# A change to a kernel

A Trainium2 kernel in raw Bass. Each change is traced through the code before it is run; then its result is given, and at the end why.

## The inputs

From the reference program:

~~~python
D_MODEL = 1024
BATCH = 1
SEQ = 128
DEPTH = 2
DEC_BATCH = 1
DEC_SEQ = 1024
PAST_LEN = 128
GRID_W = 64
HEAD_DIM = 64
ROPE_PAIRS = HEAD_DIM // 4
ROPE_THETA = 10000.0
Q_BLOCK = 128
EPS = 1e-6
DA_HEADS = 4
DA_VDIM = 2 * HEAD_DIM
DA_QK_W = DA_HEADS * 2 * HEAD_DIM
DA_W = DA_HEADS * DA_VDIM
ML_HEADS = 4
ML_DIM = 128
ML_W = ML_HEADS * ML_DIM
ML_CHUNK = 128
N_GATES = 2 * 2 * ML_HEADS
EVEN_WIDTHS = (DA_QK_W, DA_QK_W, DA_W, ML_W, ML_W, ML_W, ML_W, N_GATES)
EVEN_IN = 2 * DA_QK_W + DA_W + 4 * ML_W + N_GATES
MIX_W = DA_W + ML_W
GQA_Q_HEADS = 16
GQA_KV_HEADS = 4
GQA_GROUP = GQA_Q_HEADS // GQA_KV_HEADS
ODD_WIDTHS = (GQA_Q_HEADS * HEAD_DIM, GQA_KV_HEADS * HEAD_DIM, GQA_KV_HEADS * HEAD_DIM)
ODD_IN = (GQA_Q_HEADS + 2 * GQA_KV_HEADS) * HEAD_DIM
D_FF = -(-8 * D_MODEL // (3 * 256)) * 256
N_EVEN = (DEPTH + 1) // 2
N_ODD = DEPTH // 2
F32 = jnp.float32
kernel_name = 'hybrid_flow_diffattn_mlstm_gqa_step'
~~~

The reference program's inputs, by name, type and shape:

~~~text
x_prompt: float32 [1, 128, 1024]
x_sample: float32 [1, 1024, 1024]
c: float32 [1, 1024]
cache_da_k: float32 [1, 1, 128, 4, 2, 64]
cache_da_v: float32 [1, 1, 128, 4, 128]
state_mlstm_C: float32 [1, 1, 2, 4, 128, 128]
state_mlstm_n: float32 [1, 1, 2, 4, 128]
state_mlstm_m: float32 [1, 1, 2, 4]
cache_gqa_k: float32 [1, 1, 128, 4, 64]
cache_gqa_v: float32 [1, 1, 128, 4, 64]
c_ctx: float32 [1024]
norm1: float32 [2, 1024]
norm2: float32 [2, 1024]
w_mod: float32 [2, 1024, 6144]
b_mod: float32 [2, 6144]
w_in_even: float32 [1, 1024, 3600]
b_gate_even: float32 [1, 2, 2, 4]
qk_gain_even: float32 [1, 2, 2, 64]
lam_even: float32 [1, 4, 64]
da_norm_even: float32 [1, 128]
ml_norm_even: float32 [1, 128]
w_out_even: float32 [1, 1024, 1024]
w_in_odd: float32 [1, 1024, 1536]
qk_gain_odd: float32 [1, 2, 64]
w_out_odd: float32 [1, 1024, 1024]
w_ffn_in: float32 [2, 1024, 5632]
w_ffn_out: float32 [2, 2816, 1024]
~~~

## The kernel

This version passes the check below. Parts that the changes do not touch are left out, as marked.

~~~python
from contextlib import ExitStack
import numpy as np
import concourse.bass as bass
from concourse import mybir
F32 = mybir.dt.float32
F32R = mybir.dt.float32r
ACT = mybir.ActivationFunctionType
ALU = mybir.AluOpType
AX = mybir.AxisListType
P = 128
D = 1024
KB = D // P
NT = 9
# ... lines 14 to 25 left out
ML_D = 128
AUG = ML_D + 1
# ... lines 28 to 39 left out
class Link:
    def __init__(self, eng, sem, base=0):
        self.eng, self.sem, self.base, self.n = eng, sem, base, 0
    def __call__(self, ins):
        ins.then_inc(self.sem, 1)
        self.n += 1
        self.eng.wait_ge(self.sem, self.base + self.n)
class Program:
# ... lines 48 to 90 left out
    def load_parameters(self):
# ... lines 92 to 94 left out
        with ExitStack() as s:
# ... lines 96 to 98 left out
            with nc.Block() as block:
# ... lines 100 to 109 left out
                def _(dve):
# ... lines 111 to 113 left out
                    link(nc.vector.tensor_reduce(dots[:], prod[:], AX.X, ALU.add))
# ... lines 115 to 117 left out
                    link(nc.vector.tensor_scalar(self.map_weight[:, 1:2], self.map_weight[:, 1:2], -LAM_INIT, None, ALU.add))
# ... lines 119 to 123 left out
    def modulation(self):
# ... lines 125 to 130 left out
        with ExitStack() as s:
# ... lines 132 to 139 left out
            def over_chunks(eng, body):
                for layer in range(2):
                    for c in range(2):
                        body(layer, c, c, layer > 0)
                    with eng.Fori(1, MOD_CHUNKS // 2) as r:
                        for c in range(2):
                            body(layer, r * 2 + c, c, True)
            with nc.Block() as block:
                @block.sync
                def _(sync):
                    def body(layer, c, parity, again):
                        for h in range(2):
                            n = (layer * MOD_CHUNKS + c) * 2 + h
                            slot = 2 * parity + h
                            if again:
                                sync.wait_ge(w_lo_done, n - 3)
                            sync.dma_start(raw[:, slot], w_mod[layer, c, h]).then_inc(loaded[slot], 16)
# ... lines 157 to 159 left out
                    def body(layer, c, parity, again):
                        chunk = layer * MOD_CHUNKS + c
                        for h in range(2):
                            slot = 2 * parity + h
                            act.wait_ge(loaded[slot], (c - parity) * 8 + (layer * (MOD_CHUNKS // 2) + 1) * 16)
                            if again:
                                act.wait_ge(product, chunk - 1)
                            nc.scalar.activation(hi[:, slot], raw[:, slot], ACT.Copy).then_inc(w_hi_done, 1)
                    over_chunks(act, body)
                @block.vector
                def _(dve):
# ... lines 171 to 174 left out
                    def body(layer, c, parity, again):
                        chunk = layer * MOD_CHUNKS + c
                        for h in range(2):
                            slot = 2 * parity + h
                            dve.wait_ge(w_hi_done, chunk * 2 + h + 1)
                            nc.vector.tensor_tensor(lo[:, slot], raw[:, slot], hi[:, slot].bitcast(F32), ALU.subtract).then_inc(w_lo_done, 1)
                        if not (isinstance(c, int) and c == 0):
                            read_row(chunk - 1, 1 - parity, again)
# ... lines 183 to 187 left out
                    for layer in range(2):
                        for c in range(2):
                            body(layer, c, c, layer > 0)
                        with dve.Fori(1, MOD_CHUNKS // 2) as r:
# ... lines 192 to 197 left out
                        link(nc.vector.tensor_tensor(mod[:], acc[:, :, 0:2], bias[:, :, None].broadcast_to([P, 48, 2]), ALU.add))
                        nc.vector.tensor_tensor(mod[:], acc[:, :, 2:4], mod[:], ALU.add).then_inc(acc_read, 1)
                        dve.wait_ge(acc_read, layer + 1)
                        for which, name in ((0, "norm1"), (1, "norm2")):
                            gain = self.par(name)[:, layer * KB:(layer + 1) * KB]
                            scale = mod[:, 24 * which + 8:24 * which + 16, :]
                            link(nc.vector.scalar_tensor_tensor(out=self.norm_scale[layer][which][:], in0=scale, scalar=1.0,
                                                                in1=gain[:, :, None].broadcast_to([P, KB, 2]),
                                                                op0=ALU.add, op1=ALU.mult))
                @block.tensor
                def _(pe):
                    pe.wait_ge(split, 2)
                    def turn(chunk, c, parity):
# ... lines 211 to 215 left out
                    def body(layer, c, parity, again):
                        chunk = layer * MOD_CHUNKS + c
                        if again:
                            pe.wait_ge(row_read, chunk - 1)
                        for k in range(KB):
                            if k % 4 == 0:
                                pe.wait_ge(w_lo_done, chunk * 2 + k // 4 + 1)
                            slot, cols = 2 * parity + k // 4, slice((k % 4) * 512, (k % 4 + 1) * 512)
                            for part in ((hi, lo) if k == 0 else (lo, hi)):
                                if part is hi:
                                    mm = nc.tensor.matmul(rbank[:, parity], cond[:, k], hi[:, slot, cols], start=(k == 0), stop=(k == KB - 1))
                                else:
                                    nc.tensor.matmul(rbank[0:2, parity], cond[:, k, 0:2], lo[:, slot, cols], start=False, stop=False,
                                                     skip_group_check=True)
                        mm.then_inc(product, 1)
                        if not (isinstance(c, int) and c == 0):
                            turn(chunk - 1, c - 1, 1 - parity)
                    for layer in range(2):
# ... lines 234 to 237 left out
                        with pe.Fori(1, MOD_CHUNKS // 2) as r:
                            for c in range(2):
                                body(layer, r * 2 + c, c, True)
                        turn((layer + 1) * MOD_CHUNKS - 1, MOD_CHUNKS - 1, 1)
    def norm(self, layer, which):
# ... lines 243 to 245 left out
        first = layer == 0 and which == 0
# ... lines 247 to 249 left out
        loaded = [self.sem(f"x_loaded{t}") for t in range(NT)] if first else []
# ... lines 251 to 255 left out
        with ExitStack() as s:
# ... lines 257 to 261 left out
            with nc.Block() as block:
                @block.sync
                def _(sync):
                    if first:
# ... lines 266 to 271 left out
                def _(act):
                    for t in range(NT):
                        if first:
# ... lines 275 to 288 left out
                def _(dve):
                    dve.wait_ge(squared, NT)
                    nc.vector.tensor_scalar(ss[:], ss[:], 1.0 / D, EPS, ALU.mult, ALU.add).then_inc(rms, 1)
# ... lines 292 to 332 left out
    def project(self, weights, chunks, out=None, residual=None, normed=()):
# ... lines 334 to 344 left out
        def over_chunks(eng, body):
# ... lines 346 to 348 left out
            if chunks // 2 > 1:
                with eng.Fori(1, chunks // 2) as i:
# ... lines 351 to 354 left out
        with ExitStack() as s:
# ... lines 356 to 367 left out
            with nc.Block() as block:
                @block.sync
                def _(sync):
# ... lines 371 to 374 left out
                    if residual is not None:
                        src = self.t["x"] if residual["first"] else self.t["x_kept"]
                        sync.dma_start(self.x[:], src).then_inc(x_back, 16)
                    def body(c, parity, again):
                        last = isinstance(c, int) and c == chunks - 1
                        if not last:
                            for h in range(2):
                                unit = h + 3 - RAW
                                if isinstance(c, int) and c * 2 + unit <= 2:
                                    sync.wait_ge(first_lo, unit)
                                else:
                                    sync.wait_ge(lo_done, (c - 1) * 2 + unit)
                                sync.dma_start(raw[:, h % RAW], weights[c + 1, h]).then_inc(raw_loaded[h % RAW], 16)
                        if out is not None:
                            for t in range(NT):
                                if not (isinstance(c, int) and c < len(normed)):
                                    sync.wait_ge(tile_read, c * NT + t + 1)
                                elif t == 0:
                                    sync.wait_ge(gained, c * NT + 1)
                                else:
                                    sync.wait_ge(roped, c * NL + t)
                                sync.dma_start(out[c, t], ob[:, t]).then_inc(stored[t], 16)
# ... lines 397 to 401 left out
                def _(act):
# ... lines 403 to 408 left out
                    def body(c, parity, again):
                        fixed = isinstance(c, int)
                        if not (fixed and c == chunks - 1):
                            high(c + 1, 1 - parity, not (fixed and c == 0))
                        if fixed and c < len(normed):
                            w = normed[c][0] * HD
                            for t in range(NT):
                                n = c * NT + t
                                act.wait_ge(tile_read, n + 1)
                                if n >= 2:
                                    act.wait_ge(summed, n - 1)
                                nc.scalar.activation(sq[:, n % 2, 0:w], ob[:, t, 0:w], ACT.Square).then_inc(squared, 1)
# ... lines 421 to 423 left out
                def _(pool):
# ... lines 425 to 435 left out
                    def body(c, parity, again):
                        fixed = isinstance(c, int)
                        if not (fixed and c == chunks - 1):
                            low(c + 1, 1 - parity)
                        if fixed and c < len(normed):
                            for t in range(NT):
                                n, heads = c * NT + t, normed[c][0]
                                pool.wait_ge(summed, n + 1)
                                pool.tensor_tensor(rstd[:, n % 2, 0:heads], ss[:, n % 2, 0:heads], self.minus_half[:, 0:heads],
                                                   ALU.pow).then_inc(powed, 1)
                                if t > 0:
                                    gain(c, t - 1)
                            gain(c, NT - 1)
                    over_chunks(pool, body)
                @block.tensor
                def _(pe):
# ... lines 452 to 461 left out
                    def weights_made(c, h):
                        if isinstance(c, int) and c == 0:
# ... lines 464 to 466 left out
                    def body(c, parity, again):
                        def rhs(k):
                            cols = slice((k % 4) * 512, (k % 4 + 1) * 512)
                            return hi[:, parity, k // 4, cols], lo[:, parity, k // 4, cols]
                        for t in range(NT):
                            if t >= 3:
                                pe.wait_ge(tile_read, c * NT + t - 2)
                            elif not (isinstance(c, int) and c == 0):
                                pe.wait_ge(tile_read, c * NT + (t - 2))
                            mm = tile(bank[:, t % 3], t, rhs,
                                      (lambda h: weights_made(c, h)) if t == 0 else None)
                            mm.then_inc(tile_done, 1)
                    over_chunks(pe, body)
                @block.vector
                def _(dve):
# ... lines 482 to 491 left out
                    def sum_squares(c, t):
                        n, heads = c * NT + t, normed[c][0]
                        dve.wait_ge(squared, n + 1)
                        link(nc.vector.tensor_reduce(total[:, 0:heads], sq[:, n % 2, 0:heads * HD].rearrange("p (h d) -> p h d", d=HD),
                                                     AX.X, ALU.add))
                        nc.vector.tensor_scalar(ss[:, n % 2, 0:heads], total[:, 0:heads], 1.0 / HD, EPS, ALU.mult, ALU.add).then_inc(summed, 1)
# ... lines 498 to 503 left out
                    def rotary(c, t):
# ... lines 505 to 519 left out
                        nc.vector.tensor_tensor(x[:, 1], d, e, ALU.add).then_inc(roped, 1)
                    def body(c, parity, again):
                        fresh = isinstance(c, int) and c == 0
                        if isinstance(c, int) and c < len(normed):
# ... lines 524 to 533 left out
                        for t in range(NT):
# ... lines 535 to 537 left out
                            else:
# ... lines 539 to 545 left out
                                nc.vector.tensor_tensor(self.x[:, t, cols], self.x[:, t, cols], ob[:, slot],
                                                        ALU.add).then_inc(gated, 1)
                    over_chunks(dve, body)
    def feed_forward(self, layer, gate_rows):
# ... lines 550 to 559 left out
        def over_groups(eng, body):
            body(0, True, False)
            with eng.Fori(1, GROUPS - 1) as g:
                body(g, False, False)
            body(GROUPS - 1, False, True)
        with ExitStack() as s:
# ... lines 566 to 576 left out
            with nc.Block() as block:
                @block.sync
                def _(sync):
# ... lines 580 to 583 left out
                    def body(g, first, last):
                        for j, (u, nxt) in enumerate(TURN[:2] if last else TURN):
                            sync.wait_ge(lo_done, g * UNITS + (4 + j - RAW + 1))
                            sync.dma_start(raw[:, (4 + j) % RAW], w[layer, g + nxt, u]).then_inc(loaded[(4 + j) % RAW], 16)
# ... lines 588 to 594 left out
                def _(act):
# ... lines 596 to 600 left out
                    def body(g, first, last):
                        def turn(j):
                            u, nxt = TURN[j]
                            if nxt:
                                act.wait_ge(up_sum if u % 2 else gate_sum, g * 2 + u // 2 + 1)
                            elif not first:
                                act.wait_ge(y_sum, g * 18)
                            make(g * (UNITS // RAW) + (4 + j) // RAW + 1, (4 + j) % RAW, u)
                        turn(0)
                        turn(1)
                        for b in range(2):
                            act.wait_ge(gate_sum, g * 2 + b + 1)
                            for n in range(NC3):
                                m = 3 * b + n
                                if m >= NC3 or not first:
                                    act.wait_ge(vec, g * 18 + 3 * (m - NC3) + 3)
                                nc.scalar.activation(sg[:, n], gbank[:, n, 0:TC], ACT.Silu).then_inc(silu_done, 1)
                            if not last:
                                turn(2 + 2 * b)
                                turn(3 + 2 * b)
                    over_groups(act, body)
                @block.gpsimd
                def _(pool):
# ... lines 624 to 626 left out
                    def add(g, m):
                        t, half = m // 2, m % 2
                        pool.wait_ge(y_read, g * 18 + m + 1)
                        cols = slice(half * 512, (half + 1) * 512)
                        pool.tensor_tensor(self.x[:, t, cols], self.x[:, t, cols], y[:, m % YB], ALU.add).then_inc(added, 1)
                    for u in range(4):
                        make(u + 1, u % RAW, u)
                    def body(g, first, last):
                        for j, (u, nxt) in enumerate(TURN[:2] if last else TURN):
                            make(g * UNITS + 4 + j + 1, (4 + j) % RAW, u)
                        for m in range(18):
                            if not first:
                                pool.wait_ge(added, g * 18 + m - 17)
                            add(g, m)
                    over_groups(pool, body)
                @block.tensor
                def _(pe):
# ... lines 644 to 660 left out
                    def body(g, first, last):
                        for b in range(2):
                            if b == 1:
                                gate(g, 1, False)
                            fresh = first and b == 0
                            mm = hidden(ubank, 2 * b + 1, g * UNITS + 2 * b + 2, None if fresh else (vec, g * 18 + 9 * b - 2))
                            mm.then_inc(up_sum, 1)
                        if not last:
                            gate(g + 1, 0, False)
                        pe.wait_ge(vec, g * 18 + 18)
                        pe.wait_ge(lo_done, g * UNITS + 6)
                        for m in range(18):
                            t, half = m // 2, m % 2
                            cols = slice(half * 512, (half + 1) * 512)
                            mine = slice(t * P, (t + 1) * P)
                            if m >= 2 or not first:
                                pe.wait_ge(y_read, g * 18 + m - 1)
                            for b in range(2):
                                nc.tensor.matmul(ybank[:, half], hid_hi[:, b, mine], hi[:, 4 + b, cols], start=(b == 0), stop=False)
                                nc.tensor.matmul(ybank[:, half], hid_hi[:, b, mine], lo[:, 4 + b, cols], start=False, stop=False)
                                mm = nc.tensor.matmul(ybank[:, half], hid_lo[:, b, mine], hi[:, 4 + b, cols], start=False, stop=(b == 1))
                            mm.then_inc(y_sum, 1)
# ... lines 683 to 685 left out
                def _(dve):
                    def body(g, first, last):
                        for b in range(2):
                            for n in range(NC3):
                                m = 3 * b + n
                                cols = slice(n * TC, (n + 1) * TC)
                                dve.wait_ge(up_sum, g * 2 + b + 1)
                                dve.wait_ge(silu_done, g * 6 + m + 1)
                                nc.vector.tensor_tensor(sg[:, n], sg[:, n], ubank[:, n, 0:TC], ALU.mult).then_inc(vec, 1)
                                dve.wait_ge(vec, g * 18 + 3 * m + 1)
                                nc.vector.tensor_copy(hid_hi[:, b, cols], sg[:, n]).then_inc(vec, 1)
                                dve.wait_ge(vec, g * 18 + 3 * m + 2)
                                nc.vector.tensor_tensor(hid_lo[:, b, cols], sg[:, n], hid_hi[:, b, cols].bitcast(F32),
                                                        ALU.subtract).then_inc(vec, 1)
                        for m in range(18):
                            t, half = m // 2, m % 2
                            dve.wait_ge(y_sum, g * 18 + m + 1)
                            if m >= YB or not first:
                                dve.wait_ge(added, g * 18 + m - YB + 1)
                            nc.vector.tensor_tensor(y[:, m % YB], ybank[:, half], gate_rows[:, 0 if t == 0 else 1, half * 512:half * 512 + 512],
                                                    ALU.mult).then_inc(y_read, 1)
# ... lines 707 to 795 left out
    def differential_queries(self, src, keys, values):
# ... lines 797 to 817 left out
        def step_units(t, h, kind):
# ... lines 819 to 827 left out
            else:
                nxt = None if kind == "last" else Unit(t + 1, 0, False)
            return x, back(x), back(back(x)), nxt
        def over_steps(eng, step):
# ... lines 832 to 835 left out
            with eng.Fori(2, NL) as t:
                for h in range(M):
                    step(*step_units(t, h, "latent"))
            for h in range(M):
                step(*step_units(NL, h, "last"))
            step(None, Unit(NL, M - 1, False), Unit(NL, M - 2, False), None)
            step(None, None, Unit(NL, M - 1, False), None)
        with ExitStack() as s2:
# ... lines 844 to 868 left out
            with nc.Block() as block:
                @block.sync
                def _(sync):
                    def load(t, h):
                        heads = src[0, t] if isinstance(t, int) else src[0, bass.ds(t, 1)].rearrange("a p x -> p (a x)")
# ... lines 874 to 878 left out
                    with sync.Fori(1, NT) as t:
# ... lines 880 to 883 left out
                def _(pool):
                    def row_sum(x, m):
# ... lines 886 to 891 left out
                        else:
                            base = x.s + 3 * m
                            pool.tensor_tensor(sum_, parts[:, 0:1], parts[:, 1:2], ALU.add).then_inc(summed, 1)
                            pool.wait_ge(summed, base + 1)
                            pool.tensor_tensor(sum_, sum_, parts[:, 2:3], ALU.add).then_inc(summed, 1)
# ... lines 897 to 921 left out
                def _(pe):
# ... lines 923 to 942 left out
                    def turn(v, i):
# ... lines 944 to 972 left out
                    def score_chunks(x, first, end, nxt):
                        if x is None:
                            return
                        for n in range(first, end):
# ... lines 977 to 980 left out
                    def step(x, v, w, nxt):
                        half = x.chunks if x is not None else 0
                        score_chunks(x, 1, half + 1, nxt)
                        turn(w, 2)
# ... lines 985 to 992 left out
                        turn(v, 0)
                        turn(v, 1)
# ... lines 995 to 1003 left out
                def _(act):
# ... lines 1005 to 1031 left out
                    def tile_hi(t):
                        act.wait_ge(on_turned, t + 1)
                        cols = slice(t * P, (t + 1) * P) if isinstance(t, int) else bass.ds(t * P, P)
# ... lines 1035 to 1053 left out
                def _(dve):
# ... lines 1055 to 1073 left out
                    def mix(v):
# ... lines 1075 to 1077 left out
                        nc.vector.scalar_tensor_tensor(out=first_map[:, v.slot, cols], in0=second_map[:, cols], scalar=total[:, v.slot, 1:2],
                                                       in1=first_map[:, v.slot, cols], op0=ALU.mult, op1=ALU.add).then_inc(mixed, 1)
# ... lines 1080 to 1086 left out
                    def take_output(w):
# ... lines 1088 to 1090 left out
                        nc.vector.tensor_tensor(on[:, w.h], obank[:, 0:P], low_part[:], ALU.add).then_inc(o_read, 1)
                    def mean_squares(t):
                        dve.wait_ge(squared, t + 1)
                        nc.vector.tensor_reduce(st[:, 0], on2[:], AX.X, ALU.add).then_inc(o_reduced, 1)
                        dve.wait_ge(o_reduced, t + 1)
                        nc.vector.tensor_scalar(st[:, 1], st[:, 0], 1.0 / P, EPS, ALU.mult, ALU.add).then_inc(averaged, 1)
                    def tile_lo(t):
                        dve.wait_ge(on_hi, t + 1)
                        cols = slice(t * P, (t + 1) * P) if isinstance(t, int) else bass.ds(t * P, P)
# ... lines 1100 to 1122 left out
    def grouped_queries(self, src, keys, values):
# ... lines 1124 to 1145 left out
        def step_units(t, g, kind):
# ... lines 1147 to 1155 left out
            else:
                nxt = None if kind == "last" else Unit(t + 1, 0, False)
            return x, back(x), back(back(x)), nxt
        def over_steps(eng, step):
# ... lines 1160 to 1163 left out
            with eng.Fori(2, NL) as t:
                for g in range(M):
                    step(*step_units(t, g, "latent"))
            for g in range(M):
                step(*step_units(NL, g, "last"))
            step(None, Unit(NL, M - 1, False), Unit(NL, M - 2, False), None)
            step(None, None, Unit(NL, M - 1, False), None)
        with ExitStack() as s2:
# ... lines 1172 to 1188 left out
            with nc.Block() as block:
                @block.sync
                def _(sync):
                    def load(t, g):
                        heads = src[g // 2, t] if isinstance(t, int) else src[g // 2, bass.ds(t, 1)].rearrange("a p x -> p (a x)")
# ... lines 1194 to 1198 left out
                    with sync.Fori(1, NT) as t:
# ... lines 1200 to 1203 left out
                def _(pool):
                    def scale(x, m):
# ... lines 1206 to 1211 left out
                        else:
                            pool.tensor_tensor(sum_, parts[:, 0:1], parts[:, 1:2], ALU.add).then_inc(summed, 1)
                            pool.wait_ge(summed, x.sums + (3 * m + 1))
                            pool.tensor_tensor(sum_, sum_, parts[:, 2:3], ALU.add).then_inc(summed, 1)
# ... lines 1216 to 1219 left out
                    def split_output(w):
                        pool.wait_ge(o_read, w.n + 1)
                        cols = slice(w.t * P, (w.t + 1) * P) if isinstance(w.t, int) else bass.ds(w.t * P, P)
# ... lines 1223 to 1234 left out
                def _(pe):
# ... lines 1236 to 1258 left out
                    def turn(v, i, nxt):
# ... lines 1260 to 1288 left out
                    def step(x, v, w, nxt):
                        turn(w, 4, None)
                        next_scores(x, 0, 0, nxt)
                        turn(w, 5, None)
# ... lines 1293 to 1295 left out
                        turn(w, 6, None)
                        product(w, 2)
                        next_scores(x, 0, 2, nxt)
                        turn(w, 7, None)
                        next_scores(x, 1, 0, nxt)
                        product(w, 3)
                        turn(w, 8, None)
# ... lines 1303 to 1308 left out
                        turn(v, 0, nxt)
                        next_scores(x, 2, 0, nxt)
                        turn(v, 1, None)
# ... lines 1312 to 1315 left out
                        turn(v, 2, None)
                        next_scores(x, 3, 0, nxt)
                        product(w, 8)
                        turn(v, 3, None)
# ... lines 1320 to 1375 left out
                def _(dve):
# ... lines 1377 to 1404 left out
                    def take_output(w):
# ... lines 1406 to 1408 left out
                        nc.vector.tensor_tensor(oT[0:HD], obank[0:HD, 0:M:2], low_part[:, 0:M:2], ALU.add)
                        nc.vector.tensor_tensor(oT[HD:P], obank[0:HD, 1:M:2], low_part[:, 1:M:2], ALU.add).then_inc(o_read, 1)
# ... lines 1411 to 1427 left out
    def mlstm_gates(self):
# ... lines 1429 to 1434 left out
        with ExitStack() as s:
# ... lines 1436 to 1448 left out
            with nc.Block() as block:
                @block.vector
                def _(dve):
# ... lines 1452 to 1461 left out
                    link(nc.vector.tensor_scalar(chunks(gi[:]), gb[0:R, :, 0:TC], bias[0:R, 0:1], None, ALU.add))
                    link(nc.vector.tensor_copy(chunks(gf[:]), gb[64:64 + R, :, 0:TC]))
                    link(nc.vector.tensor_scalar(gf[:], gf[:], bias[0:R, 1:2], None, ALU.add))
# ... lines 1465 to 1470 left out
                    for p, step in sets:
                        link(nc.vector.tensor_tensor_scan(bsum[p, ::step], carry[p, ::step], gf[p, ::step], 0.0, ALU.mult, ALU.add))
                        for a, b, init in ((0, P, 0.0), (P, TOK, m0[p])):
                            view = lambda x: x[p, a:b][:, ::step]
                            link(nc.vector.tensor_tensor_scan(view(m), view(gf), view(gi), init, ALU.add, ALU.max))
# ... lines 1476 to 1482 left out
                    for p, step in sets:
                        last = P - 1 if step > 0 else 0
# ... lines 1485 to 1491 left out
                        link(nc.vector.tensor_tensor(tiles(ws), tiles(a), over(tiles(r)[:, :, last:last + 1]), ALU.subtract))
                        link(nc.vector.tensor_tensor(tiles(dec), over(mp[p, :, None]), over(tiles(r)[:, :, last:last + 1]), ALU.subtract))
# ... lines 1494 to 1537 left out
    def mlstm(self, src):
        nc = self.nc
        H, W = ML_H, ML_D
# ... lines 1541 to 1543 left out
        vv = self.sb(s, "ml_v", [P, NT, H, AUG])
# ... lines 1545 to 1547 left out
        CT = self.sb(s, "ml_state", [P, 2, H, AUG])
# ... lines 1549 to 1551 left out
        with ExitStack() as s2:
# ... lines 1553 to 1557 left out
            with nc.Block() as block:
# ... lines 1559 to 1568 left out
                def _(pool):
                    pool.memset(vv[:, :, :, W:AUG], 1.0)
# ... lines 1571 to 1583 left out
                            mm = nc.tensor.matmul(sb_[:, t % 2, cols], kT[:, t % 2, cols], qT[:, t, cols], start=True, stop=True)
                        mm.then_inc(scored, 1)
                    for t in range(NT):
                        pe.wait_ge(k_scaled, t + 1)
                        if t >= 2:
                            pe.wait_ge(q_read, t - 1)
                            pe.wait_ge(k_read, t - 1)
                        for h in range(H):
                            cols = slice(h * P, (h + 1) * P)
                            nc.tensor.transpose(qb[:, t % 2, cols], q[:, t % 2, cols], self.ident)
                            mm = nc.tensor.transpose(kb[:, t % 2, cols], kk[:, t, cols], self.ident)
                        mm.then_inc(turned, 1)
                        if t > 0:
                            scores(t - 1)
                    scores(NT - 1)
                @block.scalar
                def _(act):
                    for t in range(NT):
                        act.wait_ge(turned, t + 1)
                        nc.scalar.activation(qT[:, t], qb[:, t % 2], ACT.Copy).then_inc(q_read, 1)
                @block.vector
                def _(dve):
                    for t in range(NT):
                        dve.wait_ge(turned, t + 1)
                        if t >= 2:
                            dve.wait_ge(scored, t - 1)
                        nc.vector.tensor_copy(kT[:, t % 2], kb[:, t % 2]).then_inc(k_read, 1)
                        if t > 0:
                            dve.wait_ge(scored, t)
                            nc.vector.tensor_copy(ST[:, t - 1], sb_[:, (t - 1) % 2]).then_inc(s_read, 1)
                    dve.wait_ge(scored, NT)
                    nc.vector.tensor_copy(ST[:, NT - 1], sb_[:, (NT - 1) % 2]).then_inc(s_read, 1)
        state_out, state_in = self.sem("ml_state_out"), self.sem("ml_state_in")
        staged_c, staged_q, staged_k, pool_state, pool_h = (self.sem("ml_" + x) for x in ("cols", "q_copy", "k_weighted", "decayed", "h_added"))
        r_turned, w_done, pt_done, num_done, inter_done, upd_done = (self.sem("ml_" + x) for x in ("r_turned", "w_done", "pt_done", "num_done", "inter_done", "upd_done"))
        own, state_done, h_turn, h_done, arg_done, sums_read = (self.sem("ml_" + x) for x in
            ("vector", "state_done", "h_turn", "h_done", "arg_done", "sums_read"))
        with ExitStack() as s2:
            col = self.sb(s2, "ml_cols", [P, 2, 6, H])
            qs = self.sb(s2, "ml_q_stage", [P, 2, H * P])
            kw = self.sb(s2, "ml_k_weighted", [P, 2, H * W])
            arg = self.sb(s2, "ml_arg", [P, 2, H * P])
            wt = self.sb(s2, "ml_weights", [P, 2, H * P])
            pt = self.sb(s2, "ml_weighted", [P, 2, H * P])
            inter = self.sb(s2, "ml_inter", [P, H, AUG])
            num = self.sb(s2, "ml_num", [P, H, AUG])
            hn = self.sb(s2, "ml_h_turn", [P, 2, H, W])
            den = self.sb(s2, "ml_den", [P, 3, H])
            rb = self.ps(s2, "ml_r_bank", [P, 512])
            ab = self.ps(s2, "ml_num_banks", [P, 2, 2, 256])
            bb = self.ps(s2, "ml_inter_banks", [P, 2, 2, 256])
            ub = self.ps(s2, "ml_update_banks", [P, 2, 2, 256])
            halves = lambda x: x.rearrange("p (a b) e -> p a b e", a=2)
            def turn_of(step, d):
                context = isinstance(step, int) and step == 0
# ... lines 1639 to 1651 stand in the diff
                    sync.wait_ge(state_done, 2)
                    sync.dma_start(self.t["new_state"], CT[:]).then_inc(state_out, 16)
                    sync.wait_ge(state_out, 16)
                    sync.dma_start(CT[:], self.t["state"]).then_inc(state_in, 16)
                @block.gpsimd
                def _(pool):
# ... lines 1658 to 1666 stand in the diff
                    def decay(n, d):
                        pool.wait_ge(state_in, 16)
# ... lines 1669 to 1689 stand in the diff
                        pe.wait_ge(staged_c, n + 1)
                        if not (isinstance(n, int) and n == 0):
                            pe.wait_ge(arg_done, n)
# ... lines 1693 to 1699 stand in the diff
                        if not first:
                            pe.wait_ge(staged_q, n + 1)
                            pe.wait_ge(state_in, 16)
                            pe.wait_ge(state_done, n - 1)
                            for h in range(H):
                                mm = nc.tensor.matmul(bb[:, h // 2, h % 2, 0:AUG], qs[:, d, h * P:(h + 1) * P], CT[:, d, h],
                                                      start=True, stop=True)
                            mm.then_inc(inter_done, 1)
# ... lines 1708 to 1723 stand in the diff
                def _(act):
                    def weights(n, d, tile, first):
                        act.wait_ge(arg_done, n + 1)
# ... lines 1727 to 1733 stand in the diff
                    over_turns(act, body)
                @block.vector
                def _(dve):
                    def weight_arg(n, d, tile, first):
                        mask = self.par("mask_fwd" if d == 0 else "mask_bwd")
                        dve.wait_ge(r_turned, n + 1)
                        nc.vector.scalar_tensor_tensor(out=arg[:, d].rearrange("p (h t) -> p h t", h=H), in0=rb[:].rearrange("p (h t) -> p h t", h=H),
                                                       scalar=-1.0, in1=mask[:, None, :].broadcast_to([P, H, P]),
                                                       op0=ALU.mult, op1=ALU.add).then_inc(arg_done, 1)
# ... lines 1743 to 1760 stand in the diff
                        if first:
                            nc.vector.tensor_copy(halves(num[:]), ab[:, :, :, 0:AUG]).then_inc(sums_read, 1)
                        else:
                            link(nc.vector.tensor_tensor(halves(inter[:]), bb[:, :, :, 0:AUG],
                                                         halves(col[:, d, WI, :, None].broadcast_to([P, H, AUG])), ALU.mult))
                            nc.vector.tensor_tensor(halves(num[:]), ab[:, :, :, 0:AUG], halves(inter[:]), ALU.add).then_inc(sums_read, 1)
                        dve.wait_ge(sums_read, n + 1)
                        dn = num[:, :, W]
                        link(nc.vector.scalar_tensor_tensor(out=den[:, 0], in0=dn, scalar=-1.0, in1=dn, op0=ALU.mult, op1=ALU.max))
                        link(nc.vector.tensor_tensor(den[:, 1], den[:, 0], col[:, d, EM], ALU.max))
                        link(nc.vector.reciprocal(den[:, 2], den[:, 1]))
# ... lines 1772 to 1777 stand in the diff
        o_loaded = [self.sem(f"mo_loaded{i}") for i in range(2)]
        own, squares, powed, sig, ready, turned, hi_done, lo_done = (self.sem("mo_" + x) for x in
            ("vector", "squares", "pow", "sigmoid", "ready", "turned", "hi", "lo"))
        with ExitStack() as s2:
            og = self.sb(s2, "ml_gate", [P, 2, H * W])
            st = self.sb(s2, "ml_stats", [P, 3, NT * H])
            bank = self.ps(s2, "ml_turned", [P, 2, 512])
            with nc.Block() as block:
                @block.sync
                def _(sync):
                    for t in range(NT):
                        if t >= 2:
                            sync.wait_ge(ready, t - 1)
                        sync.dma_start(og[:, t % 2], src[6, t]).then_inc(o_loaded[t % 2], 16)
                @block.gpsimd
                def _(pool):
                    pool.wait_ge(squares, 1)
                    pool.tensor_tensor(st[:, 2], st[:, 1], self.minus_half[:, 0:NT * H], ALU.pow).then_inc(powed, 1)
                @block.scalar
                def _(act):
                    for t in range(NT):
                        act.wait_ge(o_loaded[t % 2], 16 * (t // 2 + 1))
                        nc.scalar.activation(og[:, t % 2], og[:, t % 2], ACT.Sigmoid).then_inc(sig, 1)
                        if t > 0:
                            act.wait_ge(turned, t)
                            nc.scalar.activation(self.hi[:, 4:8, (t - 1) * P:t * P], bank[:, (t - 1) % 2].rearrange("p (a b) -> p a b", a=4),
                                                 ACT.Copy).then_inc(hi_done, 1)
                    act.wait_ge(turned, NT)
                    nc.scalar.activation(self.hi[:, 4:8, (NT - 1) * P:NT * P], bank[:, (NT - 1) % 2].rearrange("p (a b) -> p a b", a=4),
                                         ACT.Copy).then_inc(hi_done, 1)
                @block.vector
                def _(dve):
                    link = Link(dve, own)
                    flat = hs[:].rearrange("p t h w -> p (t h w)")
                    sq = ST[:].rearrange("p t x -> p (t x)")
                    link(nc.vector.tensor_tensor(sq, flat, flat, ALU.mult))
                    link(nc.vector.tensor_reduce(st[:, 0], sq.rearrange("p (x w) -> p x w", w=W), AX.X, ALU.add))
                    nc.vector.tensor_scalar(st[:, 1], st[:, 0], 1.0 / W, EPS, ALU.mult, ALU.add).then_inc(squares, 1)
                    dve.wait_ge(powed, 1)
                    def low(t):
                        dve.wait_ge(hi_done, t + 1)
                        cols = slice(t * P, (t + 1) * P)
                        nc.vector.tensor_tensor(self.lo[:, 4:8, cols], bank[:, t % 2].rearrange("p (a b) -> p a b", a=4),
                                                self.hi[:, 4:8, cols].bitcast(F32), ALU.subtract).then_inc(lo_done, 1)
                    for t in range(NT):
                        r = st[:, 2, t * H:(t + 1) * H]
                        link(nc.vector.tensor_tensor(hs[:, t], hs[:, t], r[:, :, None].broadcast_to([P, H, W]), ALU.mult))
                        link(nc.vector.tensor_tensor(hs[:, t], hs[:, t], self.par("ml_norm")[:, None, :].broadcast_to([P, H, W]), ALU.mult))
                        dve.wait_ge(sig, t + 1)
                        nc.vector.tensor_tensor(hs[:, t].rearrange("p h w -> p (h w)"), hs[:, t].rearrange("p h w -> p (h w)"), og[:, t % 2],
                                                ALU.mult).then_inc(ready, 1)
                        if t > 0:
                            low(t - 1)
                    low(NT - 1)
# ... lines 1832 to 1880 left out
    def half_layer(self, layer, w_out, first):
        with ExitStack() as s:
            gate = self.sb(s, "gate_tokens", [P, 2, D])
            self.gate_rows(layer, 0, gate)
            self.project(w_out, 2, residual=dict(gate=gate, first=first))
# ... lines 1886 to 1892 left out
_OUT = [("y", (P, NT, D)), ("new_k_even", (P, 512)), ("new_v_even", (P, 512)), ("new_k_odd", (P, 256)),
        ("new_v_odd", (P, 256)), ("new_state", (P, 2, ML_H, AUG)), ("new_m", (8, 1))]
# ... lines 1895 to 1897 left out
def layout(i):
# ... lines 1899 to 1927 left out
    def halves(w):
        return f(w.reshape(2, 4, P, w.shape[1] // 512, 512).transpose(3, 0, 2, 1, 4).reshape(-1, 2, P, 2048))
    w = np.asarray(i["w_in_even"])[0]
    out["w_in_even"] = halves(w[:, :3584])
# ... lines 1932 to 1934 left out
    out["w_out_even"] = halves(np.asarray(i["w_out_even"])[0])
    out["w_in_odd"] = halves(np.asarray(i["w_in_odd"])[0])
    out["w_out_odd"] = halves(np.asarray(i["w_out_odd"])[0])
# ... lines 1938 to 1968 left out
~~~

## The check

Each version is built for the chip and then run in the instruction-level simulator with its race detector on. The run must end, and the outputs must be finite and agree with the reference within bounds. A version can fail by a data race, a semaphore race, a deadlock, NaN or inf, wrong values, a read of memory that it has not written, or a refusal by the build. The simulator fills memory that was never written with NaN and refuses most reads of bytes that still belong to an earlier tile.

## Change 1, to the kernel above

~~~diff
--- before.py
+++ after.py
@@ -1639,13 +1639,15 @@
                 tile = 0 if context else (step if d == 0 else step * (-1) + NT)
                 return step * 2 + d, d, tile, context
             def over_turns(eng, body):
-                body(turn_of(0, 0), turn_of(0, 1))
-                body(turn_of(0, 1), turn_of(1, 0))
-                with eng.Fori(1, NT - 1) as i:
-                    body(turn_of(i, 0), turn_of(i, 1))
-                    body(turn_of(i, 1), turn_of(i + 1, 0))
-                body(turn_of(NT - 1, 0), turn_of(NT - 1, 1))
-                body(turn_of(NT - 1, 1), None)
+                body(turn_of(0, 0), turn_of(0, 1), None)
+                body(turn_of(0, 1), turn_of(1, 0), turn_of(0, 0))
+                body(turn_of(1, 0), turn_of(1, 1), turn_of(0, 1))
+                body(turn_of(1, 1), turn_of(2, 0), turn_of(1, 0))
+                with eng.Fori(2, NT - 1) as i:
+                    body(turn_of(i, 0), turn_of(i, 1), turn_of(i - 1, 1))
+                    body(turn_of(i, 1), turn_of(i + 1, 0), turn_of(i, 0))
+                body(turn_of(NT - 1, 0), turn_of(NT - 1, 1), turn_of(NT - 2, 1))
+                body(turn_of(NT - 1, 1), None, turn_of(NT - 1, 0))
             with nc.Block() as block:
                 @block.sync
                 def _(sync):
@@ -1658,9 +1660,13 @@
                     def stage(n, d, tile, first):
                         if not first:
                             pool.wait_ge(h_turn, n - 1)
+                        if not (isinstance(n, int) and n < 4):
+                            pool.wait_ge(pool_state, n - 3)
                         pool.tensor_copy(col[:, d], self.gate_cols[:, bass.ds(tile, 1), :, d, :].rearrange("p a q h -> p (a q) h")).then_inc(staged_c, 1)
                         pool.tensor_copy(qs[:, d], qT[:, bass.ds(tile, 1), :].rearrange("p a x -> p (a x)")).then_inc(staged_q, 1)
                         pool.wait_ge(staged_c, n + 1)
+                        if not first:
+                            pool.wait_ge(upd_done, n - 1)
                         k = kk[:, bass.ds(tile, 1), :].rearrange("p a (h w) -> p (a h) w", h=H)
                         pool.tensor_tensor(kw[:, d].rearrange("p (h w) -> p h w", h=H), k, col[:, d, WS, :, None].broadcast_to([P, H, W]),
                                            ALU.mult).then_inc(staged_k, 1)
@@ -1669,21 +1675,23 @@
                         pool.wait_ge(inter_done, n - 1)
                         pool.tensor_tensor(CT[:, d], CT[:, d], col[:, d, DEC, :, None].broadcast_to([P, H, AUG]),
                                            ALU.mult).then_inc(pool_state, 1)
-                    def add(n, d, tile):
+                    def add(n, d, tile, first):
                         pool.wait_ge(h_turn, n + 1)
+                        if not (isinstance(n, int) and n == 0):
+                            pool.wait_ge(h_done, n)
                         out = hs[:, bass.ds(tile, 1)].rearrange("p a h w -> p (a h) w")
                         pool.tensor_tensor(out, out, hn[:, d], ALU.add).then_inc(h_done, 1)
-                    def body(turn, nxt):
+                    def body(turn, nxt, last):
                         n, d, tile, first = turn
+                        if nxt is not None:
+                            stage(*nxt)
                         if not first:
                             decay(n, d)
-                        if nxt is not None:
-                            stage(*nxt)
-                        if not (isinstance(n, int) and n == 0):
-                            pool.wait_ge(h_done, n)
-                        add(n, d, tile)
+                        if last is not None:
+                            add(*last)
                     stage(*turn_of(0, 0))
                     over_turns(pool, body)
+                    add(*turn_of(NT - 1, 1))
                 @block.tensor
                 def _(pe):
                     def turn_r(n, d, tile, first):
@@ -1693,7 +1701,7 @@
                         for h in range(H):
                             mm = nc.tensor.transpose(rb[:, h * P:(h + 1) * P], col[:, d, RR, h:h + 1].to_broadcast([P, P]), self.ident)
                         mm.then_inc(r_turned, 1)
-                    def body(turn, nxt):
+                    def body(turn, nxt, last):
                         n, d, tile, first = turn
                         if not (isinstance(n, int) and n == 0):
                             pe.wait_ge(sums_read, n)
@@ -1708,16 +1716,16 @@
                         if nxt is not None:
                             turn_r(*nxt)
                         v = lambda h: vv[:, bass.ds(tile, 1), h, :].rearrange("p a e -> p (a e)")
+                        pe.wait_ge(pt_done, n + 1)
+                        for h in range(H):
+                            mm = nc.tensor.matmul(ab[:, h // 2, h % 2, 0:AUG], pt[:, d, h * P:(h + 1) * P], v(h), start=True, stop=True)
+                        mm.then_inc(num_done, 1)
                         pe.wait_ge(staged_k, n + 1)
                         if not (isinstance(n, int) and n == 0):
                             pe.wait_ge(state_done, n)
                         for h in range(H):
                             mm = nc.tensor.matmul(ub[:, h // 2, h % 2, 0:AUG], kw[:, d, h * P:(h + 1) * P], v(h), start=True, stop=True)
                         mm.then_inc(upd_done, 1)
-                        pe.wait_ge(pt_done, n + 1)
-                        for h in range(H):
-                            mm = nc.tensor.matmul(ab[:, h // 2, h % 2, 0:AUG], pt[:, d, h * P:(h + 1) * P], v(h), start=True, stop=True)
-                        mm.then_inc(num_done, 1)
                     turn_r(*turn_of(0, 0))
                     over_turns(pe, body)
                 @block.scalar
@@ -1727,7 +1735,7 @@
                         for h in range(H):
                             cols = slice(h * P, (h + 1) * P)
                             nc.scalar.activation(wt[:, d, cols], arg[:, d, cols], ACT.Exp, bias=col[:, d, A, h:h + 1]).then_inc(w_done, 1)
-                    def body(turn, nxt):
+                    def body(turn, nxt, last):
                         if nxt is not None:
                             weights(*nxt)
                     weights(*turn_of(0, 0))
@@ -1743,18 +1751,11 @@
                     def weighted_scores(n, d, tile, first):
                         dve.wait_ge(w_done, (n + 1) * H)
                         nc.vector.tensor_tensor(pt[:, d], wt[:, d], ST[:, bass.ds(tile, 1), :].rearrange("p a x -> p (a x)"), ALU.mult).then_inc(pt_done, 1)
-                    def body(turn, nxt):
+                    def body(turn, nxt, last):
                         n, d, tile, first = turn
                         link = Link(dve, own, n * 3 if first else (n - 2) * 4 + 6)
                         if nxt is not None:
                             weight_arg(*nxt)
-                        dve.wait_ge(upd_done, n + 1)
-                        upd = ub[:, :, :, 0:AUG]
-                        if first:
-                            nc.vector.tensor_copy(halves(CT[:, d]), upd).then_inc(state_done, 1)
-                        else:
-                            dve.wait_ge(pool_state, n - 1)
-                            nc.vector.tensor_tensor(halves(CT[:, d]), halves(CT[:, d]), upd, ALU.add).then_inc(state_done, 1)
                         if nxt is not None:
                             weighted_scores(*nxt)
                         dve.wait_ge(num_done, n + 1)
@@ -1772,6 +1773,13 @@
                         if not first:
                             dve.wait_ge(h_done, n - 1)
                         nc.vector.tensor_tensor(hn[:, d], num[:, :, 0:W], den[:, 2, :, None].broadcast_to([P, H, W]), ALU.mult).then_inc(h_turn, 1)
+                        dve.wait_ge(upd_done, n + 1)
+                        upd = ub[:, :, :, 0:AUG]
+                        if first:
+                            nc.vector.tensor_copy(halves(CT[:, d]), upd).then_inc(state_done, 1)
+                        else:
+                            dve.wait_ge(pool_state, n - 1)
+                            nc.vector.tensor_tensor(halves(CT[:, d]), halves(CT[:, d]), upd, ALU.add).then_inc(state_done, 1)
                     weight_arg(*turn_of(0, 0))
                     weighted_scores(*turn_of(0, 0))
                     over_turns(dve, body)
~~~

### Trace

1. The hunks in order.
 - `over_turns`: a third argument `last` (the previous turn); step 1 peeled; `Fori(2, NT - 1)`.
 - Pool `stage`: new waits on `pool_state` and `upd_done`; touches `col`, `qs`, `kw`.
 - Pool `add` and `body`: `stage(nxt)`, then `decay`, then `add(last)`; the `h_done` wait moves into `add`; a tail `add` follows. Touches `CT`, `hn`, `hs`.
 - PE `body`: signature; the numerator matmuls (`ab`, `num_done`) move ahead of the update matmuls (`ub`, `upd_done`).
 - ACT `body`: signature only.
 - DVE `body`: the `CT` update, with its `upd_done` and `pool_state` waits and its `state_done` increment, moves after the `h_turn` instruction.

2. Turn list. n = 2*step + d and NT = 9, so n runs 0..17. Peeled turns are 0,1,2,3; the loop has i = 2..7, turns 4..15; the tail has 16,17. The `last` values are None, 0, 1, 2, then n-1 everywhere: for i = 2, `turn_of(i - 1, 1)` gives n = 3 and tile (2-1)*(-1)+9 = 8. At i = 7 it gives n = 13, tile 3. `turn_of(NT - 2, 1)` is n = 15, tile 2. The extra `add(*turn_of(NT - 1, 1))` is turn 17. Each turn is added once. Tuples have four fields and `add` now takes four, so the calls match.

3. Startup on the queues. Pool stages 0, then 1, without a semaphore from DVE. PE `turn_r(0)`, `turn_r(1)` follow `staged_c` 1 and 2. DVE makes `arg` and `pt` for 0, then for 1. PE numerator(0) needs `pt_done` 1, update(0) needs `staged_k` 1. DVE then reaches `h_turn` 1, takes `upd_done` 1 and raises `state_done` to 1.
 Pool body(1) runs stage(2): `pool.wait_ge(h_turn, n - 1)` is 1, and `upd_done` 1 is met. Then add(0). PE body(1): `turn_r(2)`, numerator(1), update(1) with `state_done` 1. DVE body(1) ends with `state_done` 2, which frees the sync queue to store and reload `CT`, giving `state_in` 16.
 PE body(2) waits `state_in` 16 and `state_done` 1, then raises `inter_done` to 1. No wait so far needs its own successor.

4. Does the steady state contain a cycle? Take n = 8. Pool body(8): stage(9) needs `h_turn` 8 (turn 7), `pool_state` 6 (decay(7), pool body(7)) and `upd_done` 8 (turn 7). decay(8) needs `inter_done` 7, and turn 8's inter is the seventh. add(7) needs `h_turn` 8 and `h_done` 7.
 PE body(8): inter needs `sums_read` 8 and `state_done` 7; `turn_r(9)` needs `staged_c` 10, from stage(9), whose waits are all on turn 7; numerator(8) needs `pt_done` 9; update(8) needs `state_done` 8.
 DVE body(8): `weight_arg(9)`; numerator; `h_done` 7, which is add(6) in pool body(7); then `upd_done` 9 and `pool_state` 7, which is decay(8). All arrows go to an earlier turn or forward within the turn. The last turn has no stage: decay(17) makes `pool_state` 16, DVE wants n-1 = 16; the tail add wants `h_turn` 18 and `h_done` 17. No cycle.

5. `kw[:, d]` is rewritten by stage(n) while update(n-2) could read it. Formerly `h_turn` of n-2 came after DVE's `upd_done` wait; the move removes that. The new `pool.wait_ge(upd_done, n - 1)` stands before the multiply, and n-1 increments are turns 0..n-2. For n = 2 it is 1. This replaces the lost order exactly.

6. `col[:, d]` is rewritten by stage(n). Readers of turn n-2: `turn_r` (RR) and ACT (A) lie upstream of `pt_done` and hence of `h_turn`; DVE reads WI and EM before `h_turn` n-1, with links. Decay(n-2) reads DEC; the moved update no longer puts it before `h_turn`, so the new `pool_state` n-3 wait matters: decay(n-2) is increment number n-3. The exempt n = 2,3 follow turns 0,1, which have no decay; n = 4 waits for 1.
 The remaining reader is Pool's own WS multiply of stage(n-2). Could it be unfinished? stage(n-1) waits `staged_c` n, raised by a copy issued after that multiply. The Trainium skill's PSUM page says the GpSimd queue is strict FIFO, and its GPSIMD page warns that the cores do not wait for each other; each core handles its own 16 partitions, and both instructions here are partition-aligned, while an increment requires all eight cores. The later `staged_c` count therefore covers the multiply on each core's partitions.

7. `qs[:, d]`: inter(n-2) reads it before numerator(n-2) on PE, and `h_turn` n-1 follows `num_done`. DVE reads `bb` after only `num_done`; TensorE matmuls complete in program order per the Trainium skill's tensor page, and inter still precedes numerator, so that remains sound.

8. PSUM. `ab` and `bb` are rewritten only after `sums_read` n, at the head of PE body. `ub` is rewritten only after `state_done` n, now raised later but still the update's own increment. `rb` is guarded by `arg_done` n. Each array begins on its own banks (1+2+2+2 = 7), so PE in `ub` while DVE reads `ab` touches different banks.

9. `CT[:, d]`. Inter(n) reads after `state_done` n-1, i.e. turn n-2. Decay(n) follows inter(n) through `inter_done` n-1 and thereby that update. DVE's update follows `pool_state` n-1. The store of `new_state` follows `state_done` 2, with `CT` written by turns 0 and 1 only; turn 2's decay follows `state_in`. Values are unchanged: inter uses the undecayed state, as before.

10. `hn[:, d]`: DVE writes turn n after `h_done` n-1, and add(n-2) is increment n-1. Pool issues it in body(n-1), before anything that waits for turn n's `h_turn`. Read by add(n) after `h_turn` n+1. `hs` accumulation stays serial through `h_done` n. The initialisation of `hs` is in lines left out; the change does not move it relative to this block.

11. `num` and `den` are single buffers. Does num(n+1) overwrite while the `hn` multiply of n reads? In body(n+1), `weight_arg(n+2)` depends on stage(n+2), which waits `h_turn` n+1. Turn 17 has no next, and the former `pool_state` wait ahead of it is gone. There, the `link` on the inter multiply stands between: it is issued after turn 16's `hn` multiply on VectorE's strict FIFO, and its completion is awaited before `num` is written. `den` comes later still. Closed.

12. `pt`, `wt`, `arg`: `pt` of n+1 overwrites n-1, whose matmul is covered by `num_done` n awaited in body(n-1); `w_done` n*H was awaited before `pt` of n-1, covering `arg`; `wt` is covered because that `num_done` implies `pt_done`. `Link` bases count only links: 3 in turns 0 and 1, 4 afterwards; the moved block has none, so n*3 and (n-2)*4+6 hold.

13. Semaphores and operands. `upd_done` and `pool_state` keep one producer each, and monotone counts tolerate a second waiter. No Pool operand is in PSUM; no new buffer appears. Whether the extra loop expressions strain registers cannot be read off the code, though three-turn loops occur elsewhere in it.

14. Weighing. Every order lost by moving the state update behind `h_turn` reappears as a wait: `upd_done` for `kw`, `pool_state` for `col`. The riskiest new access is the copy into `col[:, d]` against decay's DEC read, closed by `pool.wait_ge(pool_state, n - 3)`; the turn 17 write of `num` is next, closed by the link. The forecast is a pass.

Verdict before the run: it passes the check (chance of passing: 88 in 100).

### Result

The version passed the check.

## Why change 1 passed

A near version failed with a data race:

~~~text
RaceCondition: Single-core race (core 0)
WRITE(ml_cols_66) without proper synchronization with prior op READ(ml_cols_66) which is Pool instruction #83, but this WRITE is only synchronized with Pool instructions through #80.
Prior Instruction I-3905 :  PL TensorTensor wait:S[ml_inter_done_90]>=1 out=[dt.float32@ml_state_60_set:[[1032, 128], [1, 516]]] in=[dt.float32@ml_state_60_set:[[1032, 128], [1, 516]], dt.float32@ml_cols_66_set+20:[[48, 128], [1, 4], [0, 129]]] op=AluOpType.mult  update:S[ml_decayed_84]++1
[cut]
~~~

From that version to this one:

~~~diff
--- before.py
+++ after.py
@@ -1661,4 +1661,6 @@
                         if not first:
                             pool.wait_ge(h_turn, n - 1)
+                        if not (isinstance(n, int) and n < 4):
+                            pool.wait_ge(pool_state, n - 3)
                         pool.tensor_copy(col[:, d], self.gate_cols[:, bass.ds(tile, 1), :, d, :].rearrange("p a q h -> p (a q) h")).then_inc(staged_c, 1)
                         pool.tensor_copy(qs[:, d], qT[:, bass.ds(tile, 1), :].rearrange("p a x -> p (a x)")).then_inc(staged_q, 1)
~~~

The change moves DVE's `CT` update, with its `pool_state` wait, behind the `h_turn` instruction. Before, `h_turn` of turn n-2 implied that decay(n-2) had finished, so `stage` could overwrite `col[:, d]` after `pool.wait_ge(h_turn, n - 1)` alone. Now `h_turn` says nothing about that decay, which reads `col[:, d, DEC, ...]`. The line that restores the order is `pool.wait_ge(pool_state, n - 3)`: decay(n-2) is increment number n-3, and turns 2 and 3 need none because turns 0 and 1 have no decay.

The near version lacks just that wait and its guard. Its message names a write of `ml_cols_66` against the read by Pool instruction #83, the multiply on `ml_state_60_set` waiting `ml_inter_done_90` >= 1 and updating `ml_decayed_84`: the first decay, turn 2. The writer is not printed; likely it is the `col` copy of stage(4), the next write of that slot. The write was synchronized with Pool only through #80.

The deciding rule comes from the message: a Pool compute instruction's write must be ordered by a wait or an explicit drain after an earlier Pool compute instruction's read of the same bytes, even on the same queue. The GPSIMD page says that completion does not hold back the next Pool instruction. The other lost order, `kw` against update(n-2), is restored by `pool.wait_ge(upd_done, n - 1)`.

On a chip. No chip run of this version is shown, and a pass in the simulator leaves that open.

The trace in hindsight. Step 6 decided it: it names decay's DEC read and the `pool_state` count that protects it, and the near version's message confirms that hazard. Step 13 is true in "three-turn loops occur elsewhere in it": the printed `step_units` gives `x, back(x), back(back(x)), nxt` to `step` inside `Fori(2, NL)`. The changed loop has two `body` calls per trip over six trips, i = 2 to 7. Step 6 also closes the WS multiply: stage(n-1) waits for `staged_c` n, raised by a copy issued after that multiply, and the message likewise counts order as Pool instructions "through" a number. The `upd_done` wait in `stage` stands after the copy into `col`, so it does not order that copy. Step 10 rested on left-out lines for `hs`. The pass settles the register doubt.

To carry over. When a wait moves behind a signal that other engines use, list every read that the signal used to cover, Pool's own earlier reads included, and check that each is still ordered, by a new or an existing wait with the right count or by an explicit drain.
